# A change to a kernel

A Trainium2 kernel in raw Bass. Each change is traced through the code before it is run; then its result is given, and at the end why.

## The inputs

From the reference program:

~~~python
D_MODEL = 1024
BATCH = 1
SEQ = 1024
DEPTH = 1
DEC_BATCH = 8
DEC_SEQ = 1
PAST_LEN = 1024
PAGE_SIZE = 128
HEAD_DIM = 64
A_HEADS = 8
A_KV_HEADS = 4
A_GROUP = A_HEADS // A_KV_HEADS
D_ATTN = A_HEADS * HEAD_DIM
IDX_HEADS = 8
IDX_DIM = 64
TOPK_MAX = 256
Q_BLOCK = 128
N_BUCKETS = 32
MAX_DISTANCE = 128
H_HEADS = 8
H_KEY = 64
H_VAL = 64
D_HKEY = H_HEADS * H_KEY
D_HGRN = H_HEADS * H_VAL
HG_CHUNK = 64
D_MIX = D_ATTN + D_HGRN
EPS = 1e-6
SPLIT_WIDTHS = (D_ATTN, A_KV_HEADS * HEAD_DIM, A_KV_HEADS * HEAD_DIM, D_ATTN,
                IDX_HEADS * IDX_DIM, IDX_HEADS, IDX_DIM,
                D_HKEY, D_HKEY, D_HGRN, D_HGRN)
D_IN = sum(SPLIT_WIDTHS)
kernel_name = 'hymba_dsa_hgrn2_step'
F32 = jnp.float32
_drawn_inputs = setup_inputs
def setup_inputs(seed: int = 0) -> dict:
    key = jax.random.key(seed)
    ks = jax.random.split(key, 16)
    n_pages = PAST_LEN // PAGE_SIZE
    n_pool = (DEC_BATCH * n_pages * 5) // 4
    nrm = jax.random.normal
    page_table = jax.random.permutation(ks[0], n_pool)[:DEC_BATCH * n_pages]
    page_table = page_table.reshape(DEC_BATCH, n_pages).astype(jnp.int32)
    return {
        'x_prompt': nrm(ks[1], (BATCH, SEQ, D_MODEL), F32),
        'x_sample': nrm(ks[2], (DEC_BATCH, DEC_SEQ, D_MODEL), F32),
        'cache_k': nrm(ks[3], (DEPTH, n_pool, PAGE_SIZE, A_KV_HEADS, HEAD_DIM), F32),
        'cache_v': nrm(ks[4], (DEPTH, n_pool, PAGE_SIZE, A_KV_HEADS, HEAD_DIM), F32),
        'cache_ik': nrm(ks[5], (DEPTH, n_pool, PAGE_SIZE, IDX_DIM), F32),
        'state_hgrn': 0.5 * nrm(ks[6], (DEPTH, DEC_BATCH, H_HEADS, H_KEY, H_VAL), F32),
        'page_table': page_table,
        'rel_bias': 0.5 * nrm(ks[7], (N_BUCKETS, A_HEADS), F32),
        'ln_g': 1.0 + 0.1 * nrm(ks[8], (DEPTH, D_MODEL), F32),
        'w_in': nrm(ks[9], (DEPTH, D_MODEL, D_IN), F32) * D_MODEL ** -0.5,
        'q_norm_g': 1.0 + 0.1 * nrm(ks[10], (DEPTH, HEAD_DIM), F32),
        'k_norm_g': 1.0 + 0.1 * nrm(ks[11], (DEPTH, HEAD_DIM), F32),
        'hgrn_lb': nrm(ks[12], (DEPTH + 1, D_HKEY), F32),
        'hgrn_norm_g': 1.0 + 0.1 * nrm(ks[13], (DEPTH, H_VAL), F32),
        'w_out': nrm(ks[14], (DEPTH, D_MIX, D_MODEL), F32) * D_MIX ** -0.5,
    }
def setup_inputs(seed=0):
    import zlib
    import numpy as np
    out = dict(_drawn_inputs(seed))
    spreads = {}
    factors = {'rel_bias': 3.125, 'q_norm_g': 8.0}
    for name, (base, spread) in spreads.items():
        noise = np.random.default_rng([zlib.crc32(name.encode()), seed]).standard_normal(out[name].shape)
        drawn = base * np.exp(spread * noise) if base else spread * noise
        out[name] = __import__('jax').numpy.asarray(drawn.astype(out[name].dtype))
    for name, factor in factors.items():
        out[name] = (out[name] * factor).astype(out[name].dtype)
    return out
~~~

## The kernel

This version passes the check below. Parts that the changes do not touch are left out, as marked.

~~~python
import numpy as np
import concourse.bass as bass
from concourse import mybir
from contextlib import ExitStack
F32 = mybir.dt.float32
F32R = mybir.dt.float32r
BF16 = mybir.dt.bfloat16
F16 = mybir.dt.float16
I32 = mybir.dt.int32
ACT = mybir.ActivationFunctionType
ALU = mybir.AluOpType
AX = mybir.AxisListType
P = 128
D = 1024
KC = D // P
T = 1024
NT = T // P
SB = 8
TT = T + SB
PAST = 1024
NPG = PAST // P
NPOOL = 80
HD = 64
AH, KVH, IH, HH = 8, 4, 8, 8
NG = HH // 2
SUB = 32
NSUB = P // SUB
TOPK = 256
EPS = 1e-6
NEG = -1e30
# ... lines 31 to 37 stand in the diff
NCAND = 8
SHIFTS = [28, 25, 23, 20, 17, 14, 11, 8, 5, 2, 0]
AGAIN = {1: 0, 9: 1}
# ... lines 41 to 44 left out
UNITS = [("ix", 0), ("iq", 0), ("iq", 1), ("gh", 0), ("hg", 0), ("hv", 0), ("hv", 1),
         ("hg", 1), ("k", 0), ("q", 0), ("hg", 2), ("q", 1), ("gh", 1),
         ("hg", 3), ("v", 0), ("ga", 0), ("ga", 1)]
NU = len(UNITS)
LATE = 6
NUO = D // UW
# ... lines 51 to 63 left out
def width(u):
    return XW if u == UIX else UW
FRONT = [(0, 0, 0), (1, 0, 0), (1, 1, 0), (0, 0, 1), (0, 0, 2), (1, 0, 1), (1, 1, 1), (1, 0, 2), (1, 1, 2)]
IX_JOBS = 5
def jobs(u):
    kind = UNITS[u][0] if u < NU else "out"
    if u == 0:
        return [(x, "T", b, c) for x, b, c in FRONT]
    if u == 1 or u == NU - 1:
        return []
    if u == NU - 2:
        order = [(u, 0), (u, 1), (u, 2)]
# ... lines 76 to 83 left out
JOB0 = [0]
for _u in range(NU + NUO):
    JOB0.append(JOB0[-1] + len(jobs(_u)))
LOWS = JOB0[3]
ITEMS = [(t, 4 * half + h) for half in range(2) for t in range(2, NT) for h in range(4)]
GROUPS = {6: [0], 7: [1], 8: [2], 9: [3], 10: [4], 11: [5], 12: [6], 13: [7, 8], 14: [9], 15: [10], 16: [11]}
ITEMS_AT = {n: [4 * g + x for g in gs for x in range(4)] for n, gs in GROUPS.items()}
KEYS_ROWS_AT, SAMPLE_AT, SAMPLE_SUM_AT = 5, 22, 23
def lows_for(t, h):
    chunk = t // 3
    return max(IX_JOBS, (3, 7, 9)[chunk] if h < 4 else JOB0[2] + 2 * chunk + 2)
LAST = NU - 2
NUMBERS_AT = UNITS.index(("hg", 1))
BIAS_AT = JOB0[LAST] + 12
QUERIES_AT = JOB0[LAST] + 15
ROWS_AT = JOB0[LAST - 2]
BUILD_AT = {JOB0[LAST] + q: i for q, i in ((4, 0), (6, 1), (8, 2), (10, 3), (12, 4), (14, 5), (16, 6), (17, 7))}
BANK = [n % 4 if n < JOB0[LAST] else (n - JOB0[LAST]) % 2 for n in range(JOB0[NU])]
PREV = [max([m for m in range(n) if BANK[m] == BANK[n]], default=-1) for n in range(JOB0[NU])]
OUTS = [(0, x) for x in range(6)] + [(1, 0), (1, 1), (0, 6), (1, 2), (0, 7)]
# ... lines 104 to 111 left out
STG_UNITS = [u for u in range(NU) if UNITS[u][0] in STAGED]
CHUNK0 = [JOB0[u + 2] + 4 for u in HGU]
# ... lines 114 to 121 left out
SCW = sum(P * (x + 1) for x in range(2, NT))
def hymba_step(nc, x_prompt, x_sample, w_main, w_ix, cache_kt, cache_v, cache_ikt, state, pages,
               rel, ln_g, q_g, k_g, hn_g, lbs, c_ident, c_oh, c_bits, c_e8, c_masks,
               y_prompt, y_sample, k_prompt, v_prompt, ik_prompt, s_prompt,
               k_sample, v_sample, ik_sample, s_sample):
    with ExitStack() as ctx:
        cur = [16512]
# ... lines 129 to 132 left out
        def sb(name, shape, dt=F32):
            off = cur[0]
            cur[0] += (size(shape, dt) + 31) // 32 * 32
            assert cur[0] <= 229344, (name, cur[0])
            return at(name, shape, dt, off)
        def over(start, *parts):
            out = []
            for name, shape, dt in parts:
                out.append(at(name, shape, dt, start))
                start += (size(shape, dt) + 31) // 32 * 32
            out.append(start)
            return out
        def sem(name):
            return ctx.enter_context(nc.semaphore(name))
        def ge(eng, s, v):
# ... lines 148 to 154 stand in the diff
        IW = sb("index_weight", [NT + 1, IH])
        STAT = sb("x_stats", [4, NT + 1])
        LG = sb("ln_gain", [KC])
# ... lines 158 to 168 left out
        CNT = sb("count", [7])
# ... lines 170 to 182 left out
        HM = sb("head_mask", [2 * SB + 2])
# ... lines 184 to 197 left out
        UT = sb("bias_by_distance", [UL])
        XR0 = cur[0]
        XH = sb("xT_high", [KC, TT], F32R)
        XL = sb("xT_low", [KC, TT], F32R)
        QS, KA, KB, _ = over(XR0, ("qT_stack", [AH, TT], F32R), ("kT_high", [KVH, TT], F32R),
                             ("kT_low", [KVH, TT], F32R))
        WR = sb("w_raw", [2, 4, UW])
        W0 = cur[0]
        VP = [over(W0 + o, (f"page_values_{x}", [NPG, UW], F32))[0]
              for x, o in enumerate((-8192, 0, 16384, 8192, 24576))]
        WH = sb("w_high", [2, KC, UW], F32R)
        WL = sb("w_low", [2, KC, UW], F32R)
        S0T, VBT, QHP, _e = over(W0 + 8192, ("state_in", [SB, NG, HD], F32), ("v_spread", [SB, NG, HD], F32),
                                 ("hq_padded", [SB * NG, BR], F32))
        assert _e <= cur[0]
        S0 = cur[0]
        SC = sb("scores", [SCW])
        SCS = sb("scores_sample", [PAST + 32])
        R0_ = cur[0]
        RB = sb("relu", [2, T])
        XB, _e = over(S0, ("x_rows", [6, D], F32))
        assert _e <= cur[0]
        MSK, = over(S0, ("mask", [SCW], BF16))[:1]
        HOR, HGR, HOSM, _e = over(S0 + SCW * 2, ("ho_in", [2, 512], F32), ("hgate_in", [2, 512], F32),
                                  ("ho_sample", [HD], F32))
        assert _e <= S0 + SCW * 4
        QR, KR, _ = over(S0 + SCW * 2, ("q_rows", [2, 512], F32), ("k_rows", [2, KVH, 2, HD], F32))
        SQ, _ = over(S0 + SCW * 2, ("square", [512], F32))
        XRS, YST, _ = over(S0 + SCW * 4, ("x_res", [2, UW], F32), ("y_rows", [2, UW], F32))
        MSKS, _e = over(S0 + SCW * 4, ("mask_sample", [PAST + 16], BF16))
        assert _e <= R0_, (_e, R0_)
        PTP, _e = over(S0 + SCW * 4, ("prob_T", [NPG, BR], F32))
        assert _e <= R0_, (_e, R0_)
        FB, QB, _ = over(R0_, ("decay_log", [T], F32), ("hq", [T], F32))
        PSM, _ = over(cur[0], ("prob_sample", [PAST + 4], F32))
        JK0 = cur[0]
        JK = sb("flag", [PAST + 8], F16)
        CU = sb("flag_count", [PAST + 8], F16)
        QRS, KRS, _e = over(JK0, ("q_rows_sample", [512], F32), ("k_rows_sample", [KVH, 2, HD], F32))
        assert _e <= cur[0]
        IKT2, _ = over(S0 + SCW * 4, ("index_keys_T2", [PAST], F32))
        JA, _ = over(JK0, ("square_junk", [D], BF16))
        AGR, _ = over(JK0, ("agate_in", [2, 512], F32))
        I0 = cur[0]
# ... lines 242 to 244 left out
        XB2, _ = over(I0 + IH // 2 * (T - 2 * P) * 4, ("x_rows_2", [3, D], F32))
        def x_buf(i):
            return XB[:, i, :] if i < 6 else XB2[:, i - 6, :]
        HV, HK, QI, ATB, HO, _e = over(I0, ("hv", [NT + 1, 512], F32), ("hk", [T], F32), ("q_decayed", [T], F32),
                               ("intra", [2, 2, P], F32), ("ho_rows", [NT, P], F32))
        QD, _ = over(_e - NT * P * 4, ("q_decayed_ref", [T], F32))
        assert _e <= cur[0], (_e, cur[0])
        OSM, _ = over(I0, ("out_by_head", [SB, UW], F32))
        AO, PB, _e = over(I0, ("attn_out", [NT + 1, 512], F32), ("prob", [3, T], F32))
        KP = [over(o, (f"page_keys_{x}", [2, 512], F32))[0]
              for x, o in enumerate((W0 - 8192, W0 - 4096, W0, W0 + 4096, S0 + SCW * 2, S0 + SCW * 2 + 4096))]
# ... lines 256 to 262 stand in the diff
        XD, = over(cur[0] + 1024, ("x_scale_diag", [2, 3, P], F32))[:1]
        STG = sb("stage", [4, UW])
        H0 = cur[0]
# ... lines 266 to 269 left out
        ST_OFF = cur[0]
        ST = sb("hgrn_state", [NG, P])
        TMP = sb("state_add", [2, P])
        RM = sb("scan_keep", [T], BF16)
        IXT, IKN, _e = over(H0, ("ix_T", [TT], F32), ("ik_rows", [NT + 1, HD], F32))
        IKT, _e = over(_e, ("index_keys_T", [3, PAST], F32))
# ... lines 276 to 285 stand in the diff
        def ps(bank, n=512, r=P, r0=0, o=0):
            return PSA[r0:r, bank * 512 + o:bank * 512 + o + n]
        d_q = nc.dram_tensor("q_spill", [TT, 512], F32).ap()
        d_k = nc.dram_tensor("k_spill", [TT, UW], F32).ap()
        d_ho = nc.dram_tensor("ho_spill", [TT, 512], F32).ap()
        d_gh = nc.dram_tensor("hgate_spill", [TT, 512], F32).ap()
        d_ga = nc.dram_tensor("agate_spill", [TT, 512], F32).ap()
        d_hv = nc.dram_tensor("hv_spill", [2, SB, NG, HD], F32)
        d_ut = nc.dram_tensor("bias_spill", [AH, UL], F32)
        d_ao = nc.dram_tensor("attn_sample_spill", [SB, 512], F32).ap()
        class Sems(dict):
            def __missing__(self, name):
                self[name] = sem(name)
                return self[name]
        s = Sems()
        block = ctx.enter_context(nc.Block())
        def bc(ap, n):
            return bass.AP(ap.tensor, ap.offset, list(ap.ap) + [[0, n]])
        def rep(ap, n):
            return bass.AP(ap.tensor, ap.offset, [ap.ap[0], [0, n]] + list(ap.ap[1:]))
        def f(ap):
            return ap.bitcast(F32)
        def x_rows(i):
            return x_prompt[0, i * P:(i + 1) * P, :] if i < NT else x_sample[:, 0, :]
        OH, REL, _ = over(ST_OFF, ("bucket_of_distance", [UL], F32), ("rel_bias", [AH], F32))
# ... lines 311 to 318 left out
        NA = NT * AH
# ... lines 320 to 342 left out
        def tile(m):
            return NT - 1 - m // AH
        def by_dve(m):
            return m % 2 == 1 and m >= SHARED_FROM
        EVACUATED = [sum(by_dve(x) == by_dve(m) for x in range(m + 1)) for m in range(NA)]
        def inverse_root(eng, link, out, x, tmp, done=None):
# ... lines 349 to 358 left out
        def load_weights(sp, u):
            w = width(u)
            for h in range(2):
                n = 2 * u + h
                ge(sp, s["weights_low_ready"], n - 1)
# ... lines 364 to 425 left out
        def page_numbers(eng, half):
            return [[eng.value_load(PT_[0:1, b * NPG + g:b * NPG + g + 1], min_val=0, max_val=NPOOL - 1)
                     for g in range(NPG)] for b in range(4 * half, 4 * half + 4)]
        def load_key_pages(eng, numbers, n):
            first, x = n // SB * 4, n % 6
            if n < 2:
                eng.wait_ge(s["weights_low_ready"], 2 * NU)
            elif n < 4:
                eng.wait_ge(s["job_done"], JOB0[NU])
# ... lines 435 to 442 left out
            for g, page in enumerate(numbers[n % SB // 2][first:first + 4]):
                eng.dma_start(KP[x][:, :, g * P:(g + 1) * P], cache_kt[bass.ds(page, 1)].rearrange("a d j k -> (a d) j k"))\
                    .then_inc(s[f"pages_in{x}"], 16)
        def load_value_pages(eng, numbers, n):
# ... lines 447 to 456 left out
            for g, page in enumerate(numbers[n // 2]):
                eng.dma_start(VP[x][:, g, :], cache_v[bass.ds(page, 1)].rearrange("a k n -> (a k) n"))\
                    .then_inc(s[f"pages_in{n % 6}"], 16)
        def sp_last_unit(sp, numbers, q):
# ... lines 461 to 468 left out
            if q == 14:
                sp.wait_ge(s["sample_qk_ready"], 1)
                sp.dma_start(k_sample[0, :, 0], KRS[0:SB, :, 0, :]).then_inc(s["early_outputs_stored"], 16)
# ... lines 472 to 478 stand in the diff
                    .then_inc(s["ho_out"], 16)
                sp.wait_ge(s["state_updated"], NT * NG)
                for hh in range(2):
# ... lines 482 to 486 left out
                sp.dma_start(VT[:, :, :], v_prompt[0, 0].rearrange("(t p) h d -> p t (h d)", p=P)).then_inc(s["values_in"], 16)
        def sp_tail(sp, numbers):
            def load_mix(x):
                i = ORDER[x]
                ge(sp, s["mix_transposed"], 2 * (x - 1))
                ge(sp, s["mix_attn_ready"], x - 1)
# ... lines 493 to 495 left out
            def y_part(y, a, b):
                v, x = OUTS[y]
                i = ORDER[x]
                c = slice(v * UW, (v + 1) * UW)
                return a[0, i * P:(i + 1) * P, c] if i < NT else b[:, 0, c]
            def load_res(y):
                ge(sp, s["y_ready"], y - 1)
# ... lines 503 to 532 left out
            load_weights(sp, NU)
# ... lines 534 to 544 left out
            load_weights(sp, NU + 1)
# ... lines 546 to 571 left out
        def gp_tail(gp, link, numbers):
# ... lines 573 to 576 left out
            def sample_state():
# ... lines 578 to 594 left out
                for hh in range(2):
                    ins = gp.tensor_scalar(bass.AP(QHP, hh * HD * w + hh, [[w, HD], [NG * BR + 8, SB], [BR + 2, NG]]),
                                           bass.AP(QSS, hh * HD * NG * SB, [[NG * SB, HD], [1, SB], [SB, NG]]),
# ... lines 598 to 600 left out
            def gain(x):
# ... lines 602 to 604 left out
                gp.tensor_tensor(hg, hg, rep(HNG[0:r, :], HH), ALU.mult).then_inc(s["gate_ready"], 1)
# ... lines 606 to 621 left out
            for hh in range(2):
                gp.dma_start(VBT[hh * HD:(hh + 1) * HD, :, :, :].rearrange("p b j v -> p (b j v)"),
                             bass.AP(d_hv, hh * SB * NG * HD, [[0, HD], [1, SB * NG * HD]])).then_inc(s["states_in"], 16)
# ... lines 625 to 641 left out
            for x in range(NT + 1):
                gain(x)
                gated(x)
                if x == 2:
                    split_w(gp, NU)
                if x == 5:
                    split_w(gp, NU + 1)
            split_w(gp, NU + 2)
            split_w(gp, NU + 3)
# ... lines 651 to 654 left out
        def act_query_tile(act, i):
            c, lo, hi = q_parts(i)
            act.wait_ge(s["q_rows_transposed"], i + 1)
            act.activation(QS[0:HD, 0:AH:2, c], lo, ACT.Copy)
            act.activation(QS[HD:P, 1:AH:2, c], hi, ACT.Copy).then_inc(s["q_high_ready"], 1)
        def act_sample_queries(act):
            act.wait_ge(s["sample_q_transposed"], 1)
            act.wait_ge(s["sample_q_cleared"], 1)
            for kv2 in range(2):
                for g in range(2):
                    dst = bass.AP(QPD, kv2 * HD * 512 + 2 * kv2 + g, [[512, HD], [256 + 4, 2], [4 * 32, 2], [32 + 8, 4]])
                    src = ps(6, 32, (g + 1) * HD, g * HD)\
# ... lines 667 to 676 stand in the diff
                if h == 0 and i < NT:
                    act.wait_ge(s["mix_gated"], x + 1 - (x > ORDER.index(NT)))
                    src = AO[:, i, :]
# ... lines 680 to 683 left out
                act.activation(XH[:, 4 * h:4 * h + 4, row0(i):row0(i) + rows(i)], src, ACT.Copy)\
                    .then_inc(s["mix_high_ready"], 1)
        def act_tail(act, link, high_w):
            def sample(kind, b):
                if kind == "hgrn":
                    act.wait_ge(s["sample_hgrn_ready"], 1)
                    act.activation(ps(6, HD, BR, o=320), ps(6, HD, BR, o=256), ACT.Square, accum_out=MN[0:BR, 0:1])
                    act.activation(HOSM[0:BR, :], ps(6, HD, BR, o=256), ACT.Copy).then_inc(s["sample_hgrn_copied"], 1)
                elif kind == "values" and b % 2 == 1:
                    act.wait_ge(s["sample_values_done"], b + 1)
                    o = b // 2 % 2 * UW
                    act.activation(OSM[0:SB, b // 2, :], ps(6, UW, AH, 0, o), ACT.Copy)
                    act.activation(OSM[0:SB, b // 2 + 4, :], ps(6, UW, 32 + AH, 32, o), ACT.Copy)\
# ... lines 697 to 701 left out
                elif kind == "weights":
                    high_w(NU + b)
                elif kind == "mix":
                    mix_high(act, b)
# ... lines 706 to 711 stand in the diff
                    w = P * (t + 1)
                    act.wait_ge(s["max_ready"], m + 1)
# ... lines 714 to 719 stand in the diff
                    act.wait_ge(s["probs_transposed"], m1 + 1)
                    ge(act, s["attn_values_done"], (m1 - 1) // 2)
                    if m1 == 0:
# ... lines 723 to 726 left out
                    act.activation(PTS[m1 % 3][:, :, :].rearrange("p b t -> p (b t)")[:, 0:w], ps(4, w), ACT.Copy)\
# ... lines 728 to 731 left out
            high_w(NU + 2)
            high_w(NU + 3)
# ... lines 734 to 741 left out
        def dve_norm(dve, link, chain, i):
# ... lines 743 to 749 left out
            dve.tensor_tensor(q, q, rep(QG[:, :], AH), ALU.mult)
            dve.tensor_tensor(KR[:, sl, :, 1, :], k, rep(KG[:, :], KVH), ALU.mult)
            dve.tensor_tensor(k, k, rep(KG[:, :], KVH), ALU.mult).then_inc(s["qk_normed"], 1)
        def dve_norm_sample(dve, link):
# ... lines 754 to 758 left out
            dve.tensor_tensor(q, q, rep(QG[0:SB, :], AH), ALU.mult)
            dve.tensor_tensor(k, k, rep(KG[0:SB, :], KVH), ALU.mult).then_inc(s["sample_qk_ready"], 1)
# ... lines 761 to 779 left out
        def dve_build(dve, i):
# ... lines 781 to 783 left out
            dve.tensor_copy(KA[:, :, c], k).then_inc(s["k_high_ready"], 1)
            dve.wait_ge(s["k_high_ready"], i + 1)
            dve.tensor_tensor(KB[:, :, c], k, f(KA[:, :, c]), ALU.subtract).then_inc(s["k_built"], 1)
            dve.wait_ge(s["q_high_ready"], i + 1)
            dve.tensor_tensor(QS[HD:P, 0:AH:2, c], lo, f(QS[0:HD, 0:AH:2, c]), ALU.subtract)
            dve.tensor_tensor(QS[0:HD, 1:AH:2, c], hi, f(QS[HD:P, 1:AH:2, c]), ALU.subtract).then_inc(s["q_built"], 1)
        def dve_rows(dve, link, chain):
            dve.wait_ge(s["job_copied"], JOB0[UNITS.index(("q", 1)) + 1])
# ... lines 792 to 795 left out
                link(dve.tensor_tensor(tmp, out, out, ALU.mult))
                link(dve.scalar_tensor_tensor(tmp, tmp, -0.5, x, ALU.mult, ALU.mult))
                link(dve.scalar_tensor_tensor(out, tmp, 1.5, out, ALU.add, ALU.mult))
# ... lines 799 to 807 stand in the diff
                    dve_norm_sample(dve, link)
        def dve_tail(dve, link):
            def mix_rows(x):
# ... lines 811 to 822 left out
            def mix_low(x):
                i = ORDER[x]
                c = slice(row0(i), row0(i) + rows(i))
                for n, h in enumerate((1, 0)):
# ... lines 827 to 829 left out
                    dve.tensor_tensor(XL[:, 4 * h:4 * h + 4, c], src, f(XH[:, 4 * h:4 * h + 4, c]), ALU.subtract)\
                        .then_inc(s["mix_low_ready"], 1)
            def add_residual(y):
# ... lines 833 to 835 left out
                ge(dve, s[f"y_out{y % 2}"], 16 * (y // 2))
                dve.tensor_tensor(YST[0:r, y % 2, :], ps(OBANK[y], UW, r), XRS[0:r, y % 2, :], ALU.add)\
                    .then_inc(s["y_ready"], 1)
            def sample(kind, b):
# ... lines 840 to 847 left out
                elif kind == "new_key":
                    dve.wait_ge(s["sample_spread"], 1)
                    link(dve.tensor_tensor(HMT[0:BR, :], ps(7, AH, BR), HM[0:BR, 0:8], ALU.mult))
# ... lines 851 to 910 left out
            for m in range(NA + 3):
# ... lines 912 to 914 left out
                    dve.tensor_scalar(PSM[0:BR, 0:PAST + 1], PSM[0:BR, 0:PAST + 1], SMS[0:BR, 3:4], None, ALU.mult)\
                        .then_inc(s["sample_probs_ready"], 1)
                if m < NA:
                    t, h = tile(m), m % AH
                    dve.wait_ge(s["scores_ready"], m + 1)
                    lg = ps(2 * (m % 2), P * (t + 1))
                    mask = MSK[:, SC0[t]:SC0[t] + P * (t + 1)] if t >= 2 else TRI[:, (1 - t) * P:2 * P]
                    dve.tensor_tensor_reduce(lg, lg, mask, -HD ** -0.5, 3e38, ALU.add, ALU.min, accum_out=NB[:, h:h + 1])\
                        .then_inc(s["max_ready"], 1)
                m2 = m - 3
                if m2 >= 0 and m2 % AH == AH - 1:
                    t = tile(m2)
                    dve.wait_ge(s["probs_ready"], m2 + 1)
# ... lines 928 to 931 left out
                if 0 <= m1 < NA and by_dve(m1):
                    w = P * (tile(m1) + 1)
                    dve.wait_ge(s["probs_transposed"], m1 + 1)
                    ge(dve, s["attn_values_done"], (m1 - 1) // 2)
# ... lines 936 to 945 left out
        def pe_build(pe, i):
            pe.wait_ge(s["qk_normed"], i + 1)
            if i == 0:
                pe.wait_ge(s["job_copied"], JOB0[LAST])
            ge(pe, s["k_built"], i)
# ... lines 951 to 953 left out
            ge(pe, s["q_built"], i)
# ... lines 955 to 963 left out
        def pe_tail(pe):
            def scores(m):
                t, h = tile(m), m % AH
# ... lines 967 to 988 stand in the diff
            def transposes(m):
                pe.wait_ge(s["probs_ready"], m + 1)
                if m >= 1:
# ... lines 992 to 998 left out
            def values(p):
# ... lines 1000 to 1006 left out
                if kv == 0:
                    ge(pe, s["attn_out_ready"], NT - 1 - t)
                for b in range(t + 1):
                    for g in range(2):
                        last = pe.matmul(ps(7, P, (g + 1) * HD, g * HD, kv * P), VT[:, b, kv * HD:(kv + 1) * HD],
                                         PTS[(2 * p + g) % 3][:, b, :], start=b == 0, stop=b == t)
                last.then_inc(s["attn_values_done"], 1)
            def mix(x):
# ... lines 1015 to 1020 left out
                for h in range(2):
                    ge(pe, s["mix_low_ready"], 2 * x)
# ... lines 1023 to 1027 left out
            def out(y):
                v, x = OUTS[y]
                sl, i = (NU + v) % 2, ORDER[x]
                if x == 0:
                    pe.wait_ge(s["weights_low_ready"], 2 * (NU + v) + 2)
                if OPREV[y] >= 0:
                    pe.wait_ge(s["y_ready"], OPREV[y] + 1)
                if y == IN_LOOP:
                    pe.wait_ge(s["probs_ready"], NA)
                pe.wait_ge(s["mix_low_ready"], 2 * (x + 1))
                for k in range(KC):
                    for a, ww in ((XH, WH), (XL, WH), (XH, WL)):
                        last = pe.matmul(ps(OBANK[y], UW, rows(i)), a[:, k, row0(i):row0(i) + rows(i)], ww[:, sl, k, :],
                                         start=k == 0 and a is XH and ww is WH, stop=k == KC - 1 and ww is WL)
                last.then_inc(s["out_done"], 1)
            def sample(kind, b):
                if kind == "new_key":
# ... lines 1045 to 1047 left out
                    pe.matmul(ps(7, 1, BR, o=8), E8H[0:8, :], UT[0:8, 2 * P - 1:2 * P], start=True, stop=True)\
# ... lines 1049 to 1085 left out
                elif kind == "prob_new":
                    pe.wait_ge(s["sample_probs_T_ready"], 1)
                    pe.wait_ge(s["new_prob_diag_ready"], 1)
                    pe.matmul(ps(6, BR, SB), HM[0:BR, 8:16], DG[0:BR, :], start=True, stop=True).then_inc(s["sample_spread"], 1)
# ... lines 1090 to 1097 left out
                elif kind == "values":
                    pair, half = b // 2, b % 2
                    if half == 0:
                        for x in (2 * pair, 2 * pair + 1):
                            pe.wait_ge(s[f"pages_in{x % 6}"], KEY_PAGES[x % 6] + 128 * (x // 6 + 1))
                        ge(pe, s["sample_out_copied"], pair)
# ... lines 1104 to 1106 left out
                    out_ = [ps(6, UW, 32 * x + AH, 32 * x, pair % 2 * UW) for x in range(2)]
                    for g in range(4 * half, 4 * half + 4):
# ... lines 1109 to 1111 left out
                    if half == 1:
# ... lines 1113 to 1123 left out
            for m in range(NA):
                if m + 1 < NA:
# ... lines 1126 to 1135 left out
            values(NA // 2 - 1)
# ... lines 1137 to 1141 left out
        def _(sp):
# ... lines 1143 to 1148 left out
            sp.dma_start(LG[:, :], bass.AP(ln_g.tensor, 0, [[1, P], [P, KC]]), allow_slow_non_contiguous=True).then_inc(s["gain_in"], 16)
# ... lines 1150 to 1152 left out
            for hh in range(2):
                sp.dma_start(PGX[hh * HD:(hh + 1) * HD, :].rearrange("p (a g) -> p a g", g=NPG),
                             bass.AP(pages.tensor, hh * NPG, [[0, HD], [2 * NPG, SB // 2], [1, NPG]])).then_inc(s["page_rows_in"], 16)
            for dst, src in ((PT_[0:1, :], pages), (LBR[:, :, :], lbs), (BITF[:, :], c_bits),
# ... lines 1157 to 1163 stand in the diff
            sp.wait_ge(s["index_rows_copied"], 3)
            sp.dma_start(ik_prompt[0, 0].rearrange("(t p) d -> p t d", p=P), IKN[:, 0:NT, :])\
                .then_inc(s["early_outputs_stored"], 16)
            sp.dma_start(ik_sample[0, :, 0, :], IKN[0:SB, NT, :]).then_inc(s["early_outputs_stored"], 16)
            sp.wait_ge(s["bias_table_copied"], 1)
            sp.dma_start(d_ut.ap(), UT[0:AH, :]).then_inc(s["bias_table_out"], 16)
            load_weights(sp, 4)
            staged = 0
            for u in range(3, NU):
                kind, a = UNITS[u]
                late = LATE if (u == 3 or u - 2 in HGU) and u < LAST else -1
                if u + 2 < NU and late < 0:
                    load_weights(sp, u + 2)
                if u == NUMBERS_AT:
                    sp.wait_ge(s["const_in"], CONSTS_IN)
                    numbers = page_numbers(sp, 0)
                for q, (v, form, i, c) in enumerate(jobs(u)):
                    n = JOB0[u] + q
                    kind, a = UNITS[v]
                    if q == late and u + 2 < NU:
                        load_weights(sp, u + 2)
                    if u == LAST:
# ... lines 1186 to 1189 left out
                    if kind in STAGED:
                        ge(sp, s["job_copied"], n + 1)
# ... lines 1192 to 1195 left out
                        else:
                            dst = dst[row0(i):row0(i) + rows(i), a * UW:(a + 1) * UW]
                        sp.dma_start(dst, STG[0:rows(i), staged % 4, :]).then_inc(s[f"rows_out{staged % 4}"], 16)
                        staged += 1
                if kind == "hv":
                    ge(sp, s["job_copied"], JOB0[u + 1])
                    for hh in range(2):
                        src = HV[0:SB, NT, a * UW:(a + 1) * UW].rearrange("b (j h v) -> b h j v", h=2, v=HD)
                        sp.dma_start(d_hv.ap()[hh, :, 2 * a:2 * a + 2, :], src[:, hh]).then_inc(s["hv_out"], 16)
                if u - 3 in HGU[:NG - 1]:
                    j = HGU.index(u - 3)
                    ge(sp, s["chunk_output_copied"], NT * (j + 1))
# ... lines 1208 to 1211 left out
        def _(gp):
            chain = [0]
            def link(ins):
                chain[0] += 1
                ins.then_inc(s["gp_chain"], 1)
                gp.wait_ge(s["gp_chain"], chain[0])
# ... lines 1218 to 1221 left out
            def prep(j):
                if j < NG - 1:
                    gp.wait_ge(s["decay_sums_ready"], j + 1)
                    ge(gp, s["chunk_output_ready"], NT * j)
                    ge(gp, s["state_updated"], NT * j)
                    ge(gp, s["ho_out"], 16 * j)
# ... lines 1228 to 1254 left out
            def load_index_keys(bp):
                if bp == 3:
                    gp.wait_ge(s["x_transposed"], 2 * KC)
                for g in range(NPG):
                    ge(gp, s[f"index_pages_in{bp}"], 16 * g)
                    dst = IKT2[:, g * P:(g + 1) * P] if bp == 3 else IKT[:, bp, g * P:(g + 1) * P]
                    col = bp * NPG + g
                    gp.indirect_dma_start(dst, None, cache_ikt.rearrange("a d k -> (a d) k"),
                                          bass.IndirectOffsetOnAxis(ap=PGX[:, col:col + 1], axis=0))\
# ... lines 1264 to 1271 left out
            gp.wait_ge(s["page_rows_in"], 32)
            link(gp.tensor_scalar(PGX[:, :], PGX[:, :], float(HD), 0.0, ALU.mult, ALU.add))
# ... lines 1274 to 1280 stand in the diff
            load_index_keys(1)
            split_w(gp, 3)
            load_index_keys(2)
            load_index_keys(3)
            for u in range(2, NU):
                if u > 3 and u + 1 < NU and u not in HGU[1:] and u - 2 not in HGU:
# ... lines 1287 to 1307 left out
                for n in range(JOB0[u], JOB0[u + 1]):
                    for event in EVENTS.get(n, ()):
                        chunk(*event)
                    if n == JOB0[LAST] + 8:
                        load_key_pages(gp, numbers, 1)
                    if u in HGU[1:] and n - JOB0[u] in (1, 3):
                        split_half(gp, u + 1, (n - JOB0[u]) // 2)
            gp_tail(gp, link, numbers)
        @block.scalar
        def _(act):
            chain = [0]
            def link(ins):
                chain[0] += 1
                ins.then_inc(s["act_chain"], 1)
                act.wait_ge(s["act_chain"], chain[0])
            def squares(i):
                r = rows(i)
                act.wait_ge(s[f"x_in{i}"], 16)
                ge(act, s["x_squares_ready"], i)
                act.activation(JA[0:r, :], x_buf(i)[0:r], ACT.Square,
                               accum_out=STAT[0:r, 0, i:i + 1]).then_inc(s["x_squares_ready"], 1)
            def high_x(c, ks):
                t0, cw = CHUNKS[c]
                for k in ks:
                    act.wait_ge(s["x_transposed"], KC * c + k + 1)
                    act.activation(XH[:, k, t0:t0 + cw], ps(4 + k % 4, cw), ACT.Copy, scale=LG[:, k:k + 1])\
                        .then_inc(s["x_high_ready"], 1)
            def high_w(u):
# ... lines 1336 to 1338 left out
                elif NU > u > 2:
                    act.wait_ge(s["job_done"], JOB0[u - 1])
                elif u == NU:
                    act.wait_ge(s["sample_values_done"], SB)
                elif u == NU + 1:
                    act.wait_ge(s["sample_values_done"], SB)
                    act.wait_ge(s["sample_attn_out"], 16 * KVH)
                elif u > NU + 1:
                    act.wait_ge(s["out_done"], OEND[u - NU - 2])
                for h in range(2):
                    act.wait_ge(s[f"weights_in{h}"], 16 * (u + 1))
                    act.activation(WH[:, u % 2, 4 * h:4 * h + 4, 0:w], WR[:, h, :, 0:w], ACT.Copy)\
                        .then_inc(s["weights_high_ready"], 1)
            def prep_log(j):
                act.wait_ge(s["job_copied"], JOB0[HGU[j] + 1])
# ... lines 1354 to 1374 left out
            def chunk(kind, j, c):
                n = NT * j + c
                if kind == "intra":
                    act.wait_ge(s["intra_products_ready"], n + 1)
# ... lines 1379 to 1383 left out
                    act.activation(KTN[:, n % 2, :], ps(6 + n % 2, P, o=256), ACT.Copy).then_inc(s["intra_copied"], 1)
# ... lines 1385 to 1392 left out
                else:
# ... lines 1394 to 1401 left out
                    act.activation(HO[:, c, :], ps(4, P), ACT.Copy, scale=HD ** -0.5).then_inc(s["chunk_output_copied"], 1)
            staged = [0]
            def evac(unit, q):
# ... lines 1405 to 1408 left out
                bank = BANK[n]
# ... lines 1410 to 1455 left out
                last.then_inc(s["job_copied"], 1)
            def index_rows():
                act.wait_ge(s["job_copied"], IX_JOBS)
                act.activation(IKNEW[0:HD, :], IXT[0:HD, T:TT:2], ACT.Copy)
                act.activation(IKNEW[HD:P, :], IXT[0:HD, T + 1:TT:2], ACT.Copy).then_inc(s["new_index_keys_ready"], 1)
                for g, (lo, hi) in enumerate(((0, 5), (5, NT), (NT, NT + 1))):
# ... lines 1462 to 1465 left out
                    act.activation(IW[0:r, lo:hi, :], src[:, :, HD:XW], ACT.Copy, scale=float(IH ** -0.5 * HD ** -0.5))
                    act.activation(IKN[0:r, lo:hi, :], src[:, :, 0:HD], ACT.Copy).then_inc(s["index_rows_copied"], 1)
                act.wait_ge(s["bias_table_ready"], 1)
                act.activation(UT[0:AH, :], ps(4, UL, AH), ACT.Copy, scale=8.0).then_inc(s["bias_table_copied"], 1)
            def index_relu(m):
# ... lines 1471 to 1473 left out
                ge(act, s["index_scores_added"], m - 1)
                act.activation(RB[:, m % 2, 0:w], ps(4 + 2 * (m % 2), w), ACT.Relu).then_inc(s["index_relu_ready"], 1)
            def lower_bounds():
# ... lines 1477 to 1479 left out
                link(act.activation(NOML[:, :], OML[:, :], ACT.Copy, scale=-1.0))
# ... lines 1481 to 1492 left out
            for u in (0, *range(2, NU)):
                if 1 < u < NU - 1 and u - 2 not in HGU[:NG - 1]:
# ... lines 1495 to 1497 left out
                for q in range(len(jobs(u))):
                    n = JOB0[u] + q
# ... lines 1500 to 1516 left out
                    if u - 1 in HGU:
# ... lines 1518 to 1523 left out
                            prep_exp(j, 2)
                        if q == EXP_AT[j][3]:
                            prep_heads(j)
# ... lines 1527 to 1533 stand in the diff
                            act.activation(RI[:, 0, 0:1], IDN[:, 0:1], ACT.Exp)
                    if n == QUERIES_AT:
                        act_sample_queries(act)
            act_tail(act, link, high_w)
        @block.vector
        def _(dve):
            chain = [0]
            def link(ins):
                chain[0] += 1
                ins.then_inc(s["dve_chain"], 1)
                dve.wait_ge(s["dve_chain"], chain[0])
# ... lines 1545 to 1567 left out
            def low_x(c, ks):
                t0, cw = CHUNKS[c]
                for k in ks:
                    dve.wait_ge(s["x_high_ready"], KC * c + k + 1)
                    dve.scalar_tensor_tensor(XL[:, k, t0:t0 + cw], ps(4 + k % 4, cw), LG[:, k:k + 1],
                                             f(XH[:, k, t0:t0 + cw]), ALU.mult, ALU.subtract).then_inc(s["x_low_ready"], 1)
            def constants():
                dve.wait_ge(s["const_in"], CONSTS_IN)
# ... lines 1576 to 1583 left out
                dve.tensor_tensor(OML[:, :], LBR[:, 0, :], LBR[:, 1, :], ALU.subtract).then_inc(s["init_dve"], 1)
            def low_index(n, u, i, c):
                t0, cw = CHUNKS[c]
                dve.wait_ge(s["job_copied"], n + 1)
                if u == UIX:
                    hi = min(T - t0, cw)
                    for stack in (IB[0:HD, t0:t0 + hi], IA[HD:P, t0:t0 + hi]):
                        last = dve.tensor_tensor(stack, ps(BANK[n], hi, HD), f(IA[0:HD, t0:t0 + hi]), ALU.subtract)
                else:
# ... lines 1593 to 1595 left out
                    dve.tensor_tensor(IQS[HD:P, 2 * j, dst], ps(BANK[n], hi - lo, HD, o=lo), f(IQS[0:HD, 2 * j, dst]),
                                      ALU.subtract)
                    last = dve.tensor_tensor(IQS[0:HD, 2 * j + 1, dst], ps(BANK[n], hi - lo, P, HD, lo),
                                             f(IQS[HD:P, 2 * j + 1, dst]), ALU.subtract)
# ... lines 1600 to 1611 left out
            def index_weights():
                dve.wait_ge(s["index_weights_spread"], 1)
                dve.wait_ge(s["const_in"], CONSTS_IN)
# ... lines 1615 to 1710 left out
        def _(pe):
# ... lines 1712 to 1721 left out
            def chunk(kind, j, c):
                n = NT * j + c
                bank = 6 + n % 2
                v = HV[:, c, j * P:(j + 1) * P]
                if kind == "intra":
# ... lines 1727 to 1737 left out
                    pe.transpose(ps(bank, P, o=256), KT[:, o + c * P:o + (c + 1) * P], IDN[:, :]).then_inc(s["intra_products_ready"], 1)
# ... lines 1739 to 1771 left out
            def index_rows():
                pe.wait_ge(s["job_copied"], IX_JOBS)
# ... lines 1774 to 1779 left out
                pe.wait_ge(s["const_in"], CONSTS_IN)
                pe.matmul(ps(4, UL, AH), REL[0:32, :], OH[0:32, :], start=True, stop=True).then_inc(s["bias_table_ready"], 1)
                pe.matmul(ps(5, BR, P, HD), E8H[0:8, :], E8H[0:8, :], start=True, stop=True).then_inc(s["bias_table_ready"], 1)
            def sample_index():
                pe.wait_ge(s["index_relu_ready"], len(ITEMS))
                pe.wait_ge(s["const_in"], CONSTS_IN)
# ... lines 1786 to 1799 left out
            def unit(group):
                begun = set()
                for q, (u, form, i, c) in enumerate(jobs(group)):
# ... lines 1803 to 1808 left out
                    if m >= 0:
                        pe.wait_ge(s["job_copied"], m + 1)
# ... lines 1811 to 1930 left out
~~~

## The check

Each version is built for the chip and then run in the instruction-level simulator with its race detector on. The run must end, and the outputs must be finite and agree with the reference within bounds. A version can fail by a data race, a semaphore race, a deadlock, NaN or inf, wrong values, a read of memory that it has not written, or a refusal by the build. The simulator fills memory that was never written with NaN and refuses most reads of bytes that still belong to an earlier tile. The race detector takes semaphore waits and drains, with what follows from them, as order. Queue order serves between TensorE's matmuls and transposes, except in the row-tile case below; on another engine it does not order a compute instruction's write after an earlier compute instruction's read, whatever the distance. It also counts as data races, when nothing orders them, two engines on one PSUM bank and 32-partition quadrant, reads included; two matmuls from different row tiles of one tiling mode into one bank and quadrant; and two Pool instructions in which different Q7 cores both read or both write the same 16 partitions, the cores being counted from each operand's start partition. A wait on an engine's compute instruction covers its earlier compute instructions. Most reads of SBUF or PSUM bytes last written under another tensor's name are refused, padding included.

## Change 1, to the kernel above

~~~diff
--- before.py
+++ after.py
@@ -31,7 +31,7 @@
 UNSEEN = -3e38
 UW = 256
 NEAR = 2 * P
-CONSTS_IN = 14 * 16
+CONSTS_IN = 13 * 16
 UL = 383
 ROUNDS = 31
 BR = SB * AH
@@ -148,7 +148,6 @@
             if v > 0:
                 eng.wait_ge(s, v)
         IDN = sb("ident", [P])
-        ANR = sb("antidiagonal_r", [P], F32R)
         QG = sb("q_gain", [HD])
         KG = sb("k_gain", [HD])
         HNG = sb("hgrn_gain", [HD])
@@ -256,7 +255,7 @@
         QPD, JKS, CUS, _ = over(I0, ("q_padded", [2, SB, 32], F32), ("flag_sample", [PAST + 8], F16),
                                 ("flag_count_sample", [PAST + 8], F16))
         assert _e <= cur[0]
-        TRF, ANT, _ = over(cur[0], ("causal_add_f", [P], F32), ("antidiagonal", [P], F32))
+        TRF, = over(cur[0], ("causal_add_f", [P], F32))[:1]
         VN, PN, DG, _e = over(cur[0] - 2048, ("v_new", [UW], F32), ("prob_new", [BR], F32), ("diag", [BR], F32))
         assert _e <= cur[0]
         PT2, = over(cur[0], ("pT_2", [NT, P], F32))[:1]
@@ -276,10 +275,9 @@
         assert _e <= H0 + 8192 + 10240 + 1024
         IQP, _ = over(ST_OFF + 2048, ("iq_padded", [4, BR], F32))
         RSM, _e = over(H0, ("relu_sample", [PAST + 1], F32))
-        BRAW, = over(R0_, ("bias_raw", [AH, NEAR], F32))[:1]
-        BL, = over(R0_, ("bias_low", [AH, NEAR], F32R))[:1]
-        VT, BH, PT0, PT1, _e = over(H0, ("values_T", [NT, UW], F32), ("bias_high", [AH, NEAR], F32R),
-                                    ("pT_0", [NT, P], F32), ("pT_1", [NT, P], F32))
+        BT, = over(R0_, ("bias_by_row", [AH, NEAR], F32))[:1]
+        VT, _e = over(H0, ("values_T", [NT, UW], F32))
+        PT0, PT1, _e = over(_e + 8192, ("pT_0", [NT, P], F32), ("pT_1", [NT, P], F32))
         assert _e <= cur[0], (_e, cur[0])
         PTS = [PT0, PT1, PT2]
         PSA = ctx.enter_context(nc.psum_tensor("psum", [P, 8 * 512], F32))
@@ -472,7 +470,7 @@
             if q == 8:
                 sp.wait_ge(s["bias_table_out"], 16)
                 sp.wait_ge(s["prep_done"], NG)
-                sp.dma_start(BRAW[:, :, :], bass.AP(d_ut, 0, [[1, P], [UL, AH], [1, NEAR]])).then_inc(s["bias_in"], 16)
+                sp.dma_start(BT[:, :, :], bass.AP(d_ut, P - 1, [[-1, P], [UL, AH], [1, NEAR]])).then_inc(s["bias_in"], 16)
             if q == 15:
                 sp.wait_ge(s["chunk_output_copied"], NT * NG)
                 sp.dma_start(d_ho[0:T, (NG - 1) * P:NG * P].rearrange("(c s) n -> s c n", s=P), HO[:, :, :])\
@@ -667,10 +665,18 @@
                         .rearrange("p (c k a b) -> p c k a b", c=2, k=2, a=2)[:, :, kv2]
                     last = act.activation(dst, src, ACT.Copy)
             last.then_inc(s["sample_q_ready"], 1)
-        def act_bias(act):
-            act.wait_ge(s["bias_in"], 16)
-            act.wait_ge(s["intra_products_ready"], NT * NG)
-            act.activation(BH[:, :, :], BRAW[:, :, :], ACT.Copy).then_inc(s["bias_high_ready"], 1)
+        def near(m):
+            t = tile(m)
+            return max(t - 1, 0) * P, (t + 1) * P
+        def place_bias(act, m):
+            k0, k1 = near(m)
+            if m == 0:
+                act.wait_ge(s["bias_in"], 16)
+                act.wait_ge(s["job_copied"], JOB0[NU])
+                act.wait_ge(s["k_built"], NT)
+                act.wait_ge(s["q_built"], NT)
+            act.activation(ps(2 * (m % 2), k1 - k0, o=k0), BT[:, m % AH, NEAR - (k1 - k0):NEAR], ACT.Copy)\
+                .then_inc(s["bias_placed"], 1)
         def mix_high(act, x):
             i = ORDER[x]
             for h in (1, 0):
@@ -706,6 +712,8 @@
             for side in SIDE[-1]:
                 sample(*side)
             act.wait_ge(s["ho_out"], 16 * NG)
+            for m in range(2):
+                place_bias(act, m)
             for m in range(NA + 1):
                 if m < NA:
                     t, h = tile(m), m % AH
@@ -714,6 +722,9 @@
                     ge(act, s["probs_transposed"], m - 2)
                     act.activation(PB[:, m % 3, 0:w], ps(2 * (m % 2), w), ACT.Exp, scale=-1.0, bias=NB[:, h:h + 1],
                                    accum_out=RS[:, t % 2, h:h + 1]).then_inc(s["probs_ready"], 1)
+                    if m + 2 < NA:
+                        act.wait_ge(s["probs_ready"], m + 1)
+                        place_bias(act, m + 2)
                 m1 = m - 1
                 if m1 >= 0 and not by_dve(m1):
                     w = P * (tile(m1) + 1)
@@ -799,9 +810,6 @@
         def dve_builds(dve, link, chain):
             for i in range(NT):
                 dve_build(dve, i)
-                if i == NT - 3:
-                    dve.wait_ge(s["bias_high_ready"], 1)
-                    dve.tensor_tensor(BL[:, :, :], BRAW[:, :, :], f(BH[:, :, :]), ALU.subtract).then_inc(s["bias_low_ready"], 1)
                 if i + 2 < NT:
                     dve_norm(dve, link, chain, i + 2)
                 if i == 2:
@@ -967,22 +975,17 @@
                 w = P * (t + 1)
                 if m == 0:
                     pe.wait_ge(s["job_copied"], JOB0[NU])
-                    pe.wait_ge(s["bias_low_ready"], 1)
                     pe.wait_ge(s["masks_ready"], 6)
                     pe.wait_ge(s["k_built"], NT)
                     pe.wait_ge(s["q_built"], NT)
-                ge(pe, s["probs_ready"], m - 1)
+                pe.wait_ge(s["bias_placed"], m + 1)
                 bank = 2 * (m % 2)
                 q = QS[:, h, t * P:(t + 1) * P]
-                for c0 in range(0, w, 512):
-                    n = min(512, w - c0)
-                    pe.matmul(ps(bank, n, o=c0), q, KA[:, h // 2, c0:c0 + n], start=True, stop=False)
-                    k0, k1 = max(c0, (t - 1) * P), min(c0 + n, (t + 1) * P)
-                    if k0 < k1:
-                        for half in (BH, BL):
-                            pe.matmul(ps(bank, k1 - k0, o=k0), ANR[:, :],
-                                      half[:, h, k0 - (t - 1) * P:k1 - (t - 1) * P], start=False, stop=False)
-                    last = pe.matmul(ps(bank, n, o=c0), q, KB[:, h // 2, c0:c0 + n], start=False, stop=True)
+                k0 = near(m)[0]
+                cuts = sorted({0, k0, w} | ({512} if w > 512 else set()))
+                for c0, c1 in zip(cuts, cuts[1:]):
+                    pe.matmul(ps(bank, c1 - c0, o=c0), q, KA[:, h // 2, c0:c1], start=c0 < k0, stop=False)
+                    last = pe.matmul(ps(bank, c1 - c0, o=c0), q, KB[:, h // 2, c0:c1], start=False, stop=True)
                 last.then_inc(s["scores_ready"], 1)
             def evacuated(m):
                 pe.wait_ge(s["probs_T_dve_ready" if by_dve(m) else "probs_T_act_ready"], EVACUATED[m])
@@ -1157,7 +1160,7 @@
                              (QG[:, :], q_g), (KG[:, :], k_g), (HNG[:, :], hn_g),
                              (E8[0:8, :], c_e8[0]), (E8H[0:8, :], c_e8[1]), (OH[0:32, :], c_oh), (REL[0:32, :], rel),
                              (INM[:, :, :], c_masks[:, 0:256]),
-                             (HM[0:BR, :], c_masks[0:BR, 656:674]), (TRF[:, :], c_masks[:, 400:528]), (ANT[:, :], c_masks[:, 528:656])):
+                             (HM[0:BR, :], c_masks[0:BR, 656:674]), (TRF[:, :], c_masks[:, 400:528])):
                 sp.dma_start(dst, src).then_inc(s["const_in"], 16)
             load_weights(sp, 2)
             load_weights(sp, 3)
@@ -1274,7 +1277,6 @@
             link(gp.tensor_tensor(PGX[:, :], PGX[:, :], ROWN[:, :], ALU.add))
             load_index_keys(0)
             gp.wait_ge(s["const_in"], CONSTS_IN)
-            gp.tensor_scalar(ANR[:, :], ANT[:, :], 1.0, 0.0, ALU.mult, ALU.add)
             gp.tensor_scalar(E8B[0:8, :], E8[0:8, :], 1.0, 0.0, ALU.mult, ALU.add)
             gp.tensor_scalar(TRI[:, P:2 * P], TRF[:, :], 1.0, 0.0, ALU.mult, ALU.add)
             split_w(gp, 2)
@@ -1527,7 +1529,7 @@
                     for event in EVENTS.get(n, ()):
                         chunk(*event)
                     if n == BIAS_AT:
-                        act_bias(act)
+                        pass
                     if n in BUILD_AT:
                         act_query_tile(act, BUILD_AT[n])
                         if n == JOB0[NU] - 1:
~~~

### Trace

1. The hunks, in order.
   - `CONSTS_IN` goes from 14*16 to 13*16.
   - `ANR` and `ANT` are removed; `TRF` stays alone at its offset.
   - `BRAW`, `BL` and `BH` go; `BT` [8, 256] F32 sits at `R0_`, and `PT0`/`PT1` start at `_e + 8192`.
   - The `bias_in` DMA reads `d_ut` with offset P-1 and partition step -1.
   - `act_bias` gives way to `near` and `place_bias`: ScalarE writes the bias into PSUM banks 0-3 and increments `bias_placed`.
   - `act_tail` places m=0 and 1 before the loop, and m+2 after each Exp.
   - `dve_builds` loses the `BL` subtraction and its `bias_high_ready` wait.
   - `scores` waits on `bias_placed`, cuts columns at 0, k0, 512 and w, and uses `start=c0 < k0`.
   - The `ANT` load, the Pool copy into `ANR` and the `act_bias` call go.

2. Constants count. The printed list holds pages, LBR, BITF (3), QG, KG, HNG (3), E8, E8H, OH, REL (4), INM (1), HM, TRF and ANT (3), which makes 14. Dropping ANT leaves 13, which matches `13 * 16`.

3. Space. `VT` is 8*256*4 = 8192 bytes, and the old `BH` was also 8192, so `PT0` and `PT1` keep their offset from `H0`. `BT` is 8*256*4 = 8192 bytes, exactly the size of `RB` [2, 1024] at `R0_`, where `BRAW` and `BL` lay before. Nothing grows.

4. Is the loaded table right? `BT[p, h, j]` is UT[h, 127 - p + j]. The old product of an antidiagonal with `BRAW[p, h, j]` = UT[h, p + j] gave the same thing. The largest index is 127 + 255 = 382, inside `UL = 383`. For t=0 the slice `NEAR - 128:NEAR` starts at 128, as did the old `k0 - (t - 1) * P`. The table and slices agree.

5. Who writes `BT` before the first read? The DMA does, under the name `BT`, and `place_bias(act, 0)` has `act.wait_ge(s["bias_in"], 16)`. The DMA still waits `prep_done` for the earlier occupants of `R0_`, and `BL` formerly held those bytes through the tail, so a long life there is not new. `PSM` starts after `RB`, so it does not overlap.

6. Removed waits. `act_bias` waited for `intra_products_ready` because it wrote `BH` over `H0`; `BH` no longer exists. PE's `bias_low_ready` wait covered `BH` and `BL` only. DVE's wait on `bias_high_ready` goes together with its single reader. No printed waiter remains for either semaphore.

7. Could ScalarE's placement race with another engine on banks 0-3? For m=0 it waits `job_copied` JOB0[NU], `k_built` NT and `q_built` NT, which cover the last projection jobs and the builds. Placement m+2 follows the Exp of m and `act.wait_ge(s["probs_ready"], m + 1)`. That Exp had waited for `max_ready` m+1, which in turn followed `scores_ready` m+1. PE's matmuls, DVE's reduce and ScalarE's read of that bank pair are therefore finished. At m=0 the placement of 2 reuses banks 0-1 behind Exp 0; m=1 places 3 in banks 2-3; m=61 places 63, and m=62 places nothing.

8. Does PE stay ordered after placement? `pe.wait_ge(s["bias_placed"], m + 1)` replaces `ge(pe, s["probs_ready"], m - 1)`. Placement m itself follows `probs_ready` m-1, so the old wait is implied. Scores 0 needs 1, scores 1 needs 2, scores 63 needs 64; 2 + 62 = 64 increments occur.

9. Deadlock? ScalarE places 0 and 1 without needing scores, then waits for `max_ready` 1, which needs scores 0, which needs `bias_placed` 1. Placement m+2 needs only Exp m. No cycle is visible in the printed lines; the hidden interleaving of side work kept its place.

10. Operand legality. ScalarE writes 4-byte F32 into PSUM, which is allowed. The placed columns may span two banks only when k0 < 512 < k1, at t=4 (384 to 640). Each matmul piece is cut at 512, so no matmul crosses a bank.

11. Now the accumulation, starting with m=0: t=7, w=1024, k0=768. The cuts are 0, 512, 768 and 1024. Piece [0, 512) uses `start=True` in bank 0, which holds no bias. Piece [512, 768) has 512 < 768, so `start=True` in bank 1. Piece [768, 1024) has `start=False`, also in bank 1, over the bias.

12. What does the `start=True` at 512 do to columns 768 to 1023? The Trainium skill's PSUM page states that a first matmul clears the written-bits of the whole 2 KiB bank on the quadrants it writes, whichever columns it covers, while leaving the data. ScalarE's writes do not set the bits. So after piece [512, 768) the bits of the near columns in bank 1 are clear, and the bias lies there as plain data.

13. Next comes the KA matmul on [768, 1024) with `start=False`. With the bits clear it overwrites and sets them. The bias is gone. The KB matmul then adds its low part to q·KA. The scores are finite but lack the relative bias on both near blocks.

14. Does any line restore the bits or the order? The loop runs `zip(cuts, cuts[1:])` in ascending order, so the start piece always precedes the near piece of the same bank. The old code started the whole 512-column piece and added the bias by matmul afterwards, so the clear did no harm there.

15. Other tiles. t=6: k0=640, piece [512, 640) clears bank 1, and the bias is lost on [640, 896). t=5: k0=512, piece [0, 512) clears only bank 0; bank 1 gets no start, its bits remain set from t=6 on columns 512 to 767, and the bias survives. t=4: k0=384, piece [0, 384) clears bank 0, so [384, 512) loses its bias while [512, 640) keeps it. t=3 and t=2: k0=256 and 128, the bias is lost entirely. t=1 and t=0: k0=0, no start at all, so the bits from earlier matmuls make the bias add.

16. Is the loss visible? `rel_bias` is drawn with spread 0.5 and multiplied by 3.125, about 1.6 in the logits. `UT` carries it times 8, undone by `HD ** -0.5`. Dropping it over the nearest one to two blocks changes the softmax weights by factors of several, so the prompt rows of five of the eight tiles shift well beyond rounding.

17. Weighing. Layout, semaphores and bank order close on printed lines, and nothing printed leaves unwritten bytes or NaN. The certain fault is the bank-wide clear by the start piece before the accumulation onto ScalarE-seeded columns, on every schedule. The forecast is a run that ends with finite, wrong `y_prompt`.

Verdict before the run: it gives wrong values (chance of passing: 4 in 100).

### Result

The version was refused by the build.

~~~text
ValueError: I-763: neuron-cc cannot compile the DMA traced at kernel.py:473. Its source access pattern on bias_spill is [[-1, 128], [383, 8], [1, 256]] ([step, count] in elements, after Bass reshaped it to match the other side), starting at element 127. Dim 0 has a step of -1, and only a later dim may step backwards through DRAM. Issue one DMA for each step of dim 0, or copy in forward order and reorder afterwards (a matmul with a flipped identity reverses the partitions of finite values).
  line 1931, in kernel: r = _run(nc, [arrays], core_ids=[0])
~~~

## Trying a fix

The refusal names the `bias_in` DMA on `bias_spill`. Its 128 entries of dim 0 are the partitions of `BT`; the change set their step to -1 from element `P - 1` = 127, and only a later dim may go backwards. Row p needs elements 127 - p + j, so one DMA per partition, from element 127 - p, keeps the table, the layout of `d_ut` and ScalarE's slices. All share `bias_in`, whose wait becomes 16 * 128. Steps 11 to 15 name a second fault behind this one: a start piece in a near block's bank clears the bits. ScalarE therefore zeroes the far columns of that bank, every piece there uses `start=False`, and two full-width matmuls first set the bits of banks 1 and 3. Banks 0 and 2 get theirs from the full start pieces of tiles 7 to 5.

~~~diff
--- before.py
+++ after.py
@@ -471,5 +471,7 @@
                 sp.wait_ge(s["bias_table_out"], 16)
                 sp.wait_ge(s["prep_done"], NG)
-                sp.dma_start(BT[:, :, :], bass.AP(d_ut, P - 1, [[-1, P], [UL, AH], [1, NEAR]])).then_inc(s["bias_in"], 16)
+                for p in range(P):
+                    sp.dma_start(BT[p:p + 1, :, :], bass.AP(d_ut, P - 1 - p, [[UL, 1], [UL, AH], [1, NEAR]]))\
+                        .then_inc(s["bias_in"], 16)
             if q == 15:
                 sp.wait_ge(s["chunk_output_copied"], NT * NG)
@@ -672,8 +674,13 @@
             k0, k1 = near(m)
             if m == 0:
-                act.wait_ge(s["bias_in"], 16)
+                act.wait_ge(s["bias_in"], 16 * P)
+                act.wait_ge(s["score_bits_set"], 1)
                 act.wait_ge(s["job_copied"], JOB0[NU])
                 act.wait_ge(s["k_built"], NT)
                 act.wait_ge(s["q_built"], NT)
+            z = k0 % 512
+            if z > 0:
+                act.activation(ps(2 * (m % 2), z, o=k0 - z), BT[:, :, :].rearrange("p h j -> p (h j)")[:, 0:z],
+                               ACT.Copy, scale=0.0)
             act.activation(ps(2 * (m % 2), k1 - k0, o=k0), BT[:, m % AH, NEAR - (k1 - k0):NEAR], ACT.Copy)\
                 .then_inc(s["bias_placed"], 1)
@@ -979,4 +986,8 @@
                     pe.wait_ge(s["k_built"], NT)
                     pe.wait_ge(s["q_built"], NT)
+                if m == 0:
+                    for b in (1, 3):
+                        last = pe.matmul(ps(b), QS[:, 0, 0:P], KA[:, 0, 0:512], start=True, stop=True)
+                    last.then_inc(s["score_bits_set"], 1)
                 pe.wait_ge(s["bias_placed"], m + 1)
                 bank = 2 * (m % 2)
@@ -985,5 +996,5 @@
                 cuts = sorted({0, k0, w} | ({512} if w > 512 else set()))
                 for c0, c1 in zip(cuts, cuts[1:]):
-                    pe.matmul(ps(bank, c1 - c0, o=c0), q, KA[:, h // 2, c0:c1], start=c0 < k0, stop=False)
+                    pe.matmul(ps(bank, c1 - c0, o=c0), q, KA[:, h // 2, c0:c1], start=c0 < k0 - k0 % 512, stop=False)
                     last = pe.matmul(ps(bank, c1 - c0, o=c0), q, KB[:, h // 2, c0:c1], start=False, stop=True)
                 last.then_inc(s["scores_ready"], 1)
~~~

No source steps backwards any more, and the largest element is 127 + 7 * 383 + 255 = 3063 of 3064. Every near column meets a set bit, and every far column is either started or zeroed. The matmuls that set the bits stand where the first scores stood, so ScalarE waits for no later PE work than before. Risks are the count of 2048 on one semaphore, 128 DMAs in flight, and left-out lines that might use banks 0 to 3. Chance of passing: 74 in 100.

The patched version stopped with an error in the simulator.

~~~text
RuntimeError: I-10449: start=False matmul into psum outside an open accumulation group in that PSUM bank (none started, already stopped, or the data belongs to another group): missing start=True?
~~~

### A second try, on top of the first

The first try fell short. The source with a step of -1 is gone, but its second mend left the scores in a near block's bank to begin with `start=False`, and the simulator refuses such a matmul outside an open group. The two preparing matmuls had `stop=True`, so banks 1 and 3 held closed groups, and scores 0 reaches bank 1 at column 768 with no start of its own. The change's own pieces for t=1 and t=0 do the same, with `k0` = 0. Opening the group there with a start would instead make ScalarE's bias be overwritten. A repair has to let PE start and stop each group itself and bring in the bias outside it. DVE can add `BT` to the near columns after `scores_ready`, before its own maximum, linked because that reads the sum. PE's bank reuse then needs its `probs_ready` wait back, and `place_bias` goes.

~~~diff
--- before.py
+++ after.py
@@ -671,18 +671,4 @@
             t = tile(m)
             return max(t - 1, 0) * P, (t + 1) * P
-        def place_bias(act, m):
-            k0, k1 = near(m)
-            if m == 0:
-                act.wait_ge(s["bias_in"], 16 * P)
-                act.wait_ge(s["score_bits_set"], 1)
-                act.wait_ge(s["job_copied"], JOB0[NU])
-                act.wait_ge(s["k_built"], NT)
-                act.wait_ge(s["q_built"], NT)
-            z = k0 % 512
-            if z > 0:
-                act.activation(ps(2 * (m % 2), z, o=k0 - z), BT[:, :, :].rearrange("p h j -> p (h j)")[:, 0:z],
-                               ACT.Copy, scale=0.0)
-            act.activation(ps(2 * (m % 2), k1 - k0, o=k0), BT[:, m % AH, NEAR - (k1 - k0):NEAR], ACT.Copy)\
-                .then_inc(s["bias_placed"], 1)
         def mix_high(act, x):
             i = ORDER[x]
@@ -720,6 +706,4 @@
                 sample(*side)
             act.wait_ge(s["ho_out"], 16 * NG)
-            for m in range(2):
-                place_bias(act, m)
             for m in range(NA + 1):
                 if m < NA:
@@ -730,7 +714,4 @@
                     act.activation(PB[:, m % 3, 0:w], ps(2 * (m % 2), w), ACT.Exp, scale=-1.0, bias=NB[:, h:h + 1],
                                    accum_out=RS[:, t % 2, h:h + 1]).then_inc(s["probs_ready"], 1)
-                    if m + 2 < NA:
-                        act.wait_ge(s["probs_ready"], m + 1)
-                        place_bias(act, m + 2)
                 m1 = m - 1
                 if m1 >= 0 and not by_dve(m1):
@@ -933,4 +914,9 @@
                     t, h = tile(m), m % AH
                     dve.wait_ge(s["scores_ready"], m + 1)
+                    if m == 0:
+                        dve.wait_ge(s["bias_in"], 16 * P)
+                    k0, k1 = near(m)
+                    close = ps(2 * (m % 2), k1 - k0, o=k0)
+                    link(dve.tensor_tensor(close, close, BT[:, h, NEAR - (k1 - k0):NEAR], ALU.add))
                     lg = ps(2 * (m % 2), P * (t + 1))
                     mask = MSK[:, SC0[t]:SC0[t] + P * (t + 1)] if t >= 2 else TRI[:, (1 - t) * P:2 * P]
@@ -986,15 +972,10 @@
                     pe.wait_ge(s["k_built"], NT)
                     pe.wait_ge(s["q_built"], NT)
-                if m == 0:
-                    for b in (1, 3):
-                        last = pe.matmul(ps(b), QS[:, 0, 0:P], KA[:, 0, 0:512], start=True, stop=True)
-                    last.then_inc(s["score_bits_set"], 1)
-                pe.wait_ge(s["bias_placed"], m + 1)
+                ge(pe, s["probs_ready"], m - 1)
                 bank = 2 * (m % 2)
                 q = QS[:, h, t * P:(t + 1) * P]
-                k0 = near(m)[0]
-                cuts = sorted({0, k0, w} | ({512} if w > 512 else set()))
+                cuts = sorted({0, w} | ({512} if w > 512 else set()))
                 for c0, c1 in zip(cuts, cuts[1:]):
-                    pe.matmul(ps(bank, c1 - c0, o=c0), q, KA[:, h // 2, c0:c1], start=c0 < k0 - k0 % 512, stop=False)
+                    pe.matmul(ps(bank, c1 - c0, o=c0), q, KA[:, h // 2, c0:c1], start=True, stop=False)
                     last = pe.matmul(ps(bank, c1 - c0, o=c0), q, KB[:, h // 2, c0:c1], start=False, stop=True)
                 last.then_inc(s["scores_ready"], 1)
~~~

Each piece now lies in one bank and opens and closes its own group, so the message cannot return from the scores. The bias still comes from `BT` in plain F32, with no antidiagonal and no split. DVE's add has one PSUM input, follows `scores_ready` and precedes `max_ready`, so all later waits cover it. Remaining risks are a left-out use of the chain count or of the bytes of `BT`, and the 128 loads, which the first run may not have fully tested. Chance of passing: 84 in 100.

The patched version passed the check.

The pass confirms the forward loads and the bias add together; the patched version was not run on a chip. The patch cures the fault for the check, but gives up ScalarE's early placement for 64 linked DVE adds. In try 2, "reaches bank 1 at column 768" is false: scores 0 first reached bank 1 at column 512. "A repair has to" is also too strong: an `IDN` matmul on `BT` inside the group is another place.

## Why change 1 failed

The rule for the DMA comes from the build's message: dim 0 of a DRAM access pattern may not step backwards. Before the change the load into `BRAW` stepped dim 0 by `[1, P]`, and the antidiagonal matmul did the reversal.

The first try's run adds the simulator's rule for PSUM, as its message puts it for matmuls written as this kernel's are: a `start=False` matmul needs an accumulation group that is open in its bank. A group that has had `stop=True` does not serve, and bits that an earlier matmul left set do not replace it. The change breaks this rule too. In scores 0 the piece [512, 768) ends with `stop=True`, and the near piece of the same bank then begins with `start=False`. The old code added the bias matmuls between the start and the stop of one group. The patched version keeps every group whole and adds `BT` after its stop.

On a chip. The build refuses this version, so no program exists and nothing reaches a chip.

The trace in hindsight. What step 4 states holds, but it left out the question that decided the run. It worked out "`BT[p, h, j]` is UT[h, 127 - p + j]", bounded the index at 382, and closed with "The table and slices agree". Whether a DMA may walk dim 0 backwards was never asked; step 10, on operand legality, looked only at ScalarE's writes and matmul cuts. The removed DMA with `[[1, P], ...]` plus `ANR` shows that the older code reversed through a matmul. That hinted at the restriction without proving it.

The lost bias of steps 11 to 15 was never run. By the PSUM page of the Trainium skill, a `start=True` piece clears the written-bits of the whole bank, so the `start=False` matmul after it overwrites the bias. Those steps followed the bits and did not ask whether a group was open. Step 15 let t=1 and t=0 pass with "no start at all", a form that the message of the first try forbids, though that message names the matmul it stopped at only as `I-10449`. Step 17 forecast a run that ends with wrong values, but the build's refusal comes first.

To carry over. When a change moves a reversal from a matmul into a DMA, check the sign of the step in dim 0 of the DRAM access pattern: the build refuses a backward step there, even where every index is in bounds. When it also moves an addend out of an accumulation group, check that each `start=False` matmul still has an open group in its bank.
